# A change to a kernel

A Trainium2 kernel in raw Bass. Each change is traced through the code before it is run; then its result is given, and at the end why.

## The inputs

From the reference program:

~~~python
D_MODEL = 1024
BATCH = 1
SEQ = 512
DEPTH = 1
CHUNK = 64
Q_BLOCK = 128
ROPE_THETA = 10000.0
EPS = 1e-6
GN_EPS = 1e-5
NEG_BIG = -1e30
A_HEADS = 8
A_HEAD_DIM = 64
IDX_HEADS = 8
IDX_DIM = 64
TOPK_MAX = 256
A_WIDTH = A_HEADS * A_HEAD_DIM
R_HEADS = 4
R_QK_DIM = 128
R_V_DIM = 256
R_WIDTH = R_HEADS * R_V_DIM
D_FF = 2816
PLE_DIM = 256
IN_SPLITS = (
    A_HEADS * A_HEAD_DIM,
    A_HEAD_DIM,
    A_HEAD_DIM,
    IDX_HEADS * IDX_DIM,
    IDX_DIM,
    IDX_HEADS,
    R_HEADS * R_QK_DIM,
    R_HEADS * R_QK_DIM,
    R_HEADS * R_V_DIM,
    R_HEADS * R_V_DIM,
    D_MODEL,
    D_MODEL,
)
IN_WIDTH = sum(IN_SPLITS)
N_MIXERS = 4
NORM_EPS = 1e-6
GLA_HEADS = 4
GLA_DK = D_MODEL // 2
GLA_DV = D_MODEL
GLA_RANK = 16
GLA_TAU = 16.0
GLA_CHUNK = 64
GLA_IN = 2 * GLA_DK + 2 * GLA_DV + GLA_RANK
RWKV_HEAD = 64
RWKV_HEADS = D_MODEL // RWKV_HEAD
RWKV_DECAY_RANK = 64
RWKV_A_RANK = 64
RWKV_GATE_RANK = 128
RWKV_GN_EPS = 64e-5
RWKV_SHIFT_MIXES = 6
SB_HEADS = 16
def setup_inputs(seed=0):
    out = dict(first_inputs(seed))
    for name, value in second_inputs(seed + 1).items():
        if name != "x":
            out[name + "_2"] = value
    return out
def setup_inputs(seed=0):
    import zlib
    import numpy as np
    out = dict(_drawn_inputs(seed))
    spreads = {}
    factors = {'ffn1_norm': 3.48,
     'ret_gn': 4.979,
     'ffn2_norm': 3.613,
     'ple_norm': 31.231,
     'l0_gla_out_norm_2': 5.097,
     'l0_norm2_2': 4.155,
     'l0_ffn_conv_b_2': 4.284,
     'final_norm_2': 8.376}
    for name, (base, spread) in spreads.items():
        noise = np.random.default_rng([zlib.crc32(name.encode()), seed]).standard_normal(out[name].shape)
        drawn = base * np.exp(spread * noise) if base else spread * noise
        out[name] = jnp.asarray(drawn.astype(out[name].dtype))
    for name, factor in factors.items():
        out[name] = (out[name] * factor).astype(out[name].dtype)
    return out
~~~

## The kernel

This version passes the check below. Parts that the changes do not touch are left out, as marked.

~~~python
from contextlib import ExitStack
import numpy as np
import concourse.bass as bass
from concourse import mybir
F32 = mybir.dt.float32
F32R = mybir.dt.float32r
I32 = mybir.dt.int32
ALU = mybir.AluOpType
ACT = mybir.ActivationFunctionType
AX_X = mybir.AxisListType.X
P = 128
S = 512
NT = S // P
D = 1024
KD = D // P
FF = 2816
KF = FF // P
CHUNK = 64
# ... lines 19 to 22 left out
GVA = 256 + 16
R_HEADS, R_QK, R_V = 4, 128, 256
G_HEADS, G_DK, G_DV, G_RANK, G_TAU = 4, 128, 256, 16, 16.0
# ... lines 26 to 31 left out
BANKS = 4
# ... lines 33 to 47 left out
C_ID, C_MASK, C_INV_A, C_INV_R, C_SGN_A, C_SGN_R, NCONST = 0, P, P + CHUNK, P + CHUNK + 1, P + CHUNK + 2, P + CHUNK + 3, P + CHUNK + 4
# ... lines 49 to 66 left out
       ("rg", 2, 0), ("rsum", 1), ("rot", "rq", 2), ("topk", 3, 7),
       ("rg", 2, 1), ("rfin", 1), ("rot", "rk", 2),
       ("rv", 2), ("index", 2, 3), ("topk", 2, 0), ("rlo", 1),
       ("rq", 3), ("rscore", 2), ("index", 1, 0), ("topk", 2, 1),
       ("rk", 3), ("ry", 2), ("rsq", 2), ("index", 1, 1), ("topk", 2, 2), ("topk", 2, 3),
       ("rg", 3, 0), ("index", 1, 2),
       ("rg", 3, 1), ("rsum", 2), ("rot", "rq", 3), ("topk", 2, 4), ("index", 1, 3), ("rfin", 2),
       ("rot", "rk", 3), ("topk", 2, 5),
       ("aq", 0),
       ("rv", 3), ("rot", "aq", 0), ("topk", 2, 6), ("rlo", 2),
       ("aq", 1), ("rscore", 3), ("topk", 2, 7),
       ("aq", 2), ("ry", 3), ("rsq", 3), ("rot", "aq", 1), ("topk", 1, 0),
       ("aq", 3), ("rsum", 3), ("rot", "aq", 2), ("rfin", 3),
       ("gb", 0), ("gate", "gb", 0), ("rot", "aq", 3), ("rlo", 3), ("gate", "ga", 0), ("topk", 1, 1),
       ("ga", 0), ("logits", 3), ("topk", 1, 2), ("topk", 1, 3), ("topk", 1, 4),
       ("wb", 0), ("logits", 0), ("topk", 1, 5), ("probs", 3),
       ("gb", 1), ("attend", 3), ("gate", "gb", 1),
       ("wb", 1), ("logits", 2), ("topk", 1, 6), ("topk", 1, 7), ("probs", 0),
       ("gb", 2), ("attend", 0), ("gate", "gb", 2), ("probs", 2),
       ("wb", 2), ("attend", 2), ("logits", 1), ("probs", 1),
       ("gb", 3), ("attend", 1), ("gate", "gb", 3),
       ("wb", 3),
       ("wa", 0), ("mg", 0), ("ga", 1), ("gate", "ga", 1), ("mg", 1), ("ga", 2), ("gate", "ga", 2), ("wa", 2), ("mg", 2),
       ("ga", 3), ("gate", "ga", 3), ("mg", 3)]
for _m in range(4, KD):
# ... lines 92 to 98 stand in the diff
       ("gsc", 3), ("gt", 1), ("gr", 2), ("gkv", 3), ("gr", 3), ("gout", 3), ("gn", 2), ("gt", 2), ("gt", 3),
       ("gr", 4), ("res", 3), ("gr", 5), ("gn", 3), ("gt", 4), ("gt", 5), ("gr", 6), ("gt", 6), ("gr", 7),
       ("gt", 7)]
GLA += [("gwout", m) for m in range(KD)]
PROJECTS = {"avw": (1, 1), "rv": (2, 2), "rg": (1, 1), "kk": (1, 1), "iq": (1, 1), "rq": (1, 1), "rk": (1, 1),
            "aq": (1, 1), "attend": (0, 1), "wa": (1, 2), "ga": (1, 1), "gb": (1, 1), "wb": (1, 1), "wout": (1, 1),
            "pgate": (1, 1), "pproj": (1, 4), "gva": (3, 4), "alpha": (0, 4), "gk": (1, 1), "gq": (1, 1),
            "gv": (2, 2), "gr": (1, 1), "gout": (0, 2), "gwout": (1, 1)}
GATES = ("rg", "ga", "gb", "pgate", "gr")
ROPE = ("kk", "iq", "aq", "rq", "rk")
class Plan:
    def __init__(self):
        self.slabs = self.tiles = self.mids = 0
        self.release = []
        self.width = []
        self.first = {}
    def up(self, name):
        self.first[name] = (self.slabs, self.tiles)
        for _ in range(2 * KF):
            self.tiles += 1
            self.release.append(("tile", self.tiles))
            self.width.append(SLAB)
        self.slabs += 2 * KF
    def down(self, name):
        self.first[name] = (self.slabs, self.tiles)
# ... lines 124 to 132 left out
    def steps(self, name, steps):
        self.first[name] = (self.slabs, self.tiles)
        for step in steps:
# ... lines 136 to 138 left out
            for i in range(slabs):
                self.release.append(("tile", self.tiles))
                self.width.append({"avw": KD * AVW, "gva": min(3, KD - 3 * i) * GVA}.get(step[0], SLAB))
            self.slabs += slabs
def layer_program(nc, A, out):
    plan = Plan()
# ... lines 145 to 150 left out
    plan.steps("gla", GLA)
# ... lines 152 to 154 left out
    with ExitStack() as ctx:
        def sb(name, shape, dt=F32, on=ctx):
            return on.enter_context(nc.sbuf_tensor(name, shape, dt))
        def sem(name):
            return ctx.enter_context(nc.semaphore(name))
# ... lines 160 to 163 left out
        u_hi = sb("u_hi", [P, KD, S], F32R)
        u_lo = sb("u_lo", [P, KD, S], F32R)
# ... lines 166 to 168 left out
        rstd = sb("rstd", [P, S])
# ... lines 170 to 173 left out
        rstd_tok = sb("rstd_tok", [P, NT])
# ... lines 175 to 184 left out
        ident = consts[:, C_ID:C_ID + P]
# ... lines 186 to 215 left out
        with ExitStack() as region:
# ... lines 217 to 224 left out
            with ExitStack() as inner:
                gvt = sb("gvt", [P, 2, NT, G_DV], F32, inner)
# ... lines 227 to 230 left out
                gsc = sb("gsc", [P, NT, P], F32, inner)
                gst = sb("gst", [P, 7, G_DV], F32, inner)
                go = sb("go", [P, G_HEADS, NT, G_DV], F32, inner)
                walpha = sb("walpha", [P, 4 * P], F32, inner)
                alow_t = sb("alow_t", [P, S], F32, inner)
                alow_k = sb("alow_k", [P, NT, G_RANK], F32, inner)
        acc = ctx.enter_context(nc.psum_tensor("acc", [P, BANKS, S], F32))
        aux = ctx.enter_context(nc.psum_tensor("aux", [P, 4, S], F32))
        tok_ms, tok_out = aux[:, 0, 16:24], aux[:, 0, 32:40]
# ... lines 240 to 251 left out
        tile_done = sem("tile_done")
        tile_freed = sem("tile_freed")
# ... lines 254 to 259 left out
        diag_ready = sem("diag_ready")
        rstd_spread = sem("rstd_spread")
# ... lines 262 to 265 left out
        alow_turned = sem("alow_turned")
        alow_ready = sem("alow_ready")
# ... lines 268 to 332 left out
        gate_steps = [s[1:] if s[0] == "gate" else s for s in MIX + PLE_STEPS + GLA if s[0] in ("rg", "gate", "pgate", "gr")]
# ... lines 334 to 367 left out
        def state_bank(c):
            at = (c // 2) % 2 * G_DV
            return aux[:, c // 4 * 2 + c % 2, at:at + G_DV]
        def blk(b):
            return slice(b * P, (b + 1) * P)
# ... lines 373 to 376 left out
        def _(sp):
# ... lines 378 to 415 left out
            sp.wait_ge(tile_done, plan.first["mix"][1])
# ... lines 417 to 440 left out
            sp.wait_ge(tile_done, plan.first["ple"][1])
# ... lines 442 to 445 left out
            for i in range(3):
                load(gla0 + i, A["w_gva"][:, 3 * i * GVA:min(3 * i + 3, KD) * GVA])
# ... lines 448 to 459 left out
        def _(pool):
# ... lines 461 to 463 left out
            def lo_part(slot, width, count):
                pool.wait_ge(hi_ready, count)
                for at in range(0, width, SLAB // 2):
                    part = slice(at, min(at + SLAB // 2, width))
                    ins = pool.tensor_tensor(w_lo[:, slot, part], w_raw[:, slot, part], w_hi[:, slot, part].bitcast(F32), ALU.subtract)
# ... lines 469 to 528 left out
            for c in POOL_OUT:
                pool.tensor_tensor(h[:, c, :], h[:, c, :], rstd[:, :], ALU.mult).then_inc(out_pool, 1)
        @block.scalar
        def _(act):
# ... lines 533 to 538 left out
            def split_slabs(upto):
                while done[0] < min(upto, N):
                    n = done[0]
                    used = None
                    if n >= RING:
                        kind, count = plan.release[n - RING]
                        used = (tile_done if kind == "tile" else slab_used, count)
                    hi_part(n % RING, plan.width[n], load_count(n), used)
                    done[0] += 1
            def norm_chunk(k, c, gain, tile=None):
                if tile is not None:
                    act.wait_ge(tile_freed, tile + 1)
                if gain is not None:
                    act.activation(u_hi[:, c, :], h[:, c, :], ACT.Copy, scale=gain).then_inc(u_hi_ready, 1)
# ... lines 553 to 562 left out
            def ffn_up(f, name):
# ... lines 564 to 572 left out
                with act.Fori(0, rounds - 1) as i:
                    for b in range(2):
                        def ahead(j):
                            n = n0 + RING + j
                            hi_part(n % RING, SLAB, i * 16 + load_count(n), (tile_done, i * 4 + (t0 + j + 1)))
# ... lines 578 to 582 left out
            def conv_up(f, name):
# ... lines 584 to 606 left out
                with act.Fori(0, rounds) as i:
                    for p in (1, 2):
                        def ahead(j):
                            n = n0 + RING + j
                            hi_part(n % RING, SLAB, i * 16 + load_count(n), (tile_done, i * 4 + (t0 + j + 1)))
# ... lines 612 to 647 left out
            for c in range(KD):
                act.wait_ge(x_loaded[c], 16)
                act.activation(u_hi[:, c, :], h[:, c, :], ACT.Copy, scale=col("ffn1_norm", c)).then_inc(u_hi_ready, 1)
# ... lines 651 to 662 left out
            for step in MIX:
# ... lines 664 to 701 left out
                elif kind == "attend":
# ... lines 703 to 708 left out
                    act.activation(ya_hi[:, :, blk(b)], tmp[:, 0, :].rearrange("p (c q) -> p c q", c=4), ACT.Copy).then_inc(split_hi, 1)
# ... lines 710 to 722 left out
            def gla_hi(c):
# ... lines 724 to 726 left out
                act.activation(u_hi[:, c, :], h[:, c, :], ACT.Copy, scale=small[:, 48 + c:49 + c]).then_inc(u_hi_ready, 1)
# ... lines 728 to 750 left out
            act.dma_start(walpha[0:G_RANK, :], A["w_alpha"]).then_inc(ple_loaded, 16)
# ... lines 752 to 754 left out
            for step in GLA:
# ... lines 756 to 759 left out
                if kind == "alpha":
# ... lines 761 to 769 left out
                elif kind == "gpre":
# ... lines 771 to 778 left out
                elif kind == "gsc":
# ... lines 780 to 784 left out
                elif kind == "gout":
                    r = step[1]
                    for tt in range(NT):
# ... lines 788 to 790 left out
                        act.activation(sq[:, tt % 2, 0:G_DV], go[:, r, tt, :], ACT.Square,
                                       accum_out=head_sq[:, NT * r + tt:NT * r + tt + 1]).then_inc(go_sq, 1)
                    act.wait_ge(go_sq, NT * (r + 1))
                    act.activation(head_root[:, NT * r:NT * (r + 1)], head_sq[:, NT * r:NT * (r + 1)], ACT.Sqrt,
                                   bias=eps[:, 0:1], scale=1.0 / G_DV).then_inc(root_ready, 1)
# ... lines 796 to 809 left out
            act.activation(rstd[:, :], acc[:, 1, :], ACT.Copy).then_inc(rstd_copied, 1)
        @block.vector
        def _(dve):
            step_no = [0]
            def link(ins):
                step_no[0] += 1
                ins.then_inc(dve_step, 1)
                dve.wait_ge(dve_step, step_no[0])
# ... lines 818 to 825 left out
            def u_lo_chunk(k, c, gain):
                dve.wait_ge(u_hi_ready, KD * k + c + 1)
                dve.scalar_tensor_tensor(u_lo[:, c, :], h[:, c, :], gain, u_hi[:, c, :].bitcast(F32),
# ... lines 829 to 835 left out
            def inverse_root(dst, ms, scale, epsilon, x, root):
                link(dve.tensor_scalar(x, ms, scale, epsilon, ALU.mult, ALU.add))
                return newton(dst, x, root)
            def newton(dst, x, root):
                link(dve.reciprocal(root, root))
                link(dve.tensor_tensor(x, x, root, ALU.mult))
                link(dve.tensor_tensor(x, x, root, ALU.mult))
                link(dve.tensor_scalar(x, x, -0.5, 1.5, ALU.mult, ALU.add))
                return dve.tensor_tensor(dst, x, root, ALU.mult)
            def rstd_of_norm(roots, count):
                dve.wait_ge(root_ready, roots)
                inverse_root(rstd[:, :], aux[:, 0, :], 1.0 / D, NORM_EPS, sq[:, 0, :], sq[:, 1, :]).then_inc(rstd_ready, 1)
                dve.wait_ge(rstd_ready, count)
            def spread_diag(i, tok):
                return dve.tensor_tensor(sq[:, i, :].rearrange("p (a b) -> p a b", a=NT), ident.unsqueeze(1).to_broadcast([P, NT, P]),
                                         tok.unsqueeze(2).to_broadcast([P, NT, P]), ALU.mult)
            def rstd_by_token(roots, count, k):
                dve.wait_ge(root_ready, roots)
                link(inverse_root(tok_out[:, 0:NT], aux[:, 0, 0:NT], 1.0 / D, NORM_EPS, tok_ms[:, 0:NT], tok_root[:, 0:NT]))
                spread_diag(0, tok_out[:, 0:NT]).then_inc(diag_ready, 1)
                dve.tensor_copy(rstd_tok[:, :], tok_out[:, 0:NT])
                dve.wait_ge(rstd_spread, SPREAD.index(k) + 1)
                dve.tensor_copy(rstd[:, :], aux[:, 1, :]).then_inc(rstd_ready, 1)
                dve.wait_ge(rstd_ready, count)
            def ffn_up(f, name):
                t0 = plan.first[name][1]
                with dve.Fori(0, KF // 2) as i:
                    for b in range(2):
                        dve.wait_ge(tile_done, i * 4 + (t0 + 2 * b + 1))
                        dve.tensor_tensor(gate_t[:, b, :], acc[:, (t0 + 2 * b) % BANKS, :], rstd[:, :], ALU.mult).then_inc(tile_freed, 1)
                        dve.wait_ge(tile_done, i * 4 + (t0 + 2 * b + 2))
                        dve.tensor_tensor(up_t[:, b, :], acc[:, (t0 + 2 * b + 1) % BANKS, :], rstd[:, :], ALU.mult).then_inc(tile_freed, 1)
# ... lines 868 to 873 left out
            def conv_up(f, name):
# ... lines 875 to 879 left out
                def evict(part, i2, p):
                    c = 2 * p + part
                    dve.wait_ge(tile_done, i2 * 2 + (t0 + c + 1))
                    if p:
                        dve.wait_ge(conv_done, i2 * 2 + (c - 1))
                    dve.tensor_tensor((z_gate, z_up)[part][:, 2:2 + S], acc[:, (t0 + c) % BANKS, :], rstd[:, :], ALU.mult).then_inc(tile_freed, 1)
# ... lines 886 to 917 left out
            def table(i):
                inv, quarter = TABLES[i][:2]
                angle, turns = gate_t[:, 1, :], rstd[:, :]
# ... lines 921 to 925 left out
                link(dve.tensor_scalar(angle, gate_t[:, 0, :].bitcast(I32), consts[:, inv:inv + 1], None, ALU.mult))
                link(dve.tensor_scalar(turns.bitcast(I32), angle, 1.0 / TWO_PI, quarter, ALU.mult, ALU.add))
                link(dve.tensor_copy(turns, turns.bitcast(I32)))
                for part in (PI_A, PI_B, PI_C):
                    link(dve.scalar_tensor_tensor(angle, turns, -part, angle, ALU.mult, ALU.add))
                link(dve.tensor_scalar(angle, angle, quarter * TWO_PI, PI_MAX, ALU.add, ALU.min))
                dve.tensor_scalar(angle, angle, -PI_MAX, None, ALU.max).then_inc(angle_ready, 1)
            def ffn_down(name, k, gain, half):
                t0 = plan.first[name][1]
                for m in range(KD):
                    dve.wait_ge(tile_done, t0 + m + 1)
                    dve.scalar_tensor_tensor(h[:, m, :], acc[:, (t0 + m) % BANKS, :], half, h[:, m, :],
# ... lines 938 to 956 left out
            link(dve.tensor_copy(sin_r[:, :], up_t[:, 1, :]))
            for step in MIX:
                kind = step[0]
                n, t = plan.first[step]
                bank = acc[:, t % BANKS, :]
                if kind in PROJECTS:
                    dve.wait_ge(tile_done, t + 1)
                if kind == "avw":
                    dve.tensor_tensor(y_sq[0:AVW, 0, :], bank[0:AVW, :], rstd[0:AVW, :], ALU.mult).then_inc(tile_freed, 1)
                elif kind == "avt":
                    dve.wait_ge(avt_done, 1)
                    link(dve.tensor_copy(avt[:, :, :], aux[:, 3, 0:NT * AVW].rearrange("p (a b) -> p a b", a=NT)))
                    dve.tensor_scalar(avt[:, :, A_DIM:AVW], avt[:, :, A_DIM:AVW], A_HEADS ** -0.5, None, ALU.mult).then_inc(avt_ready, 1)
                    dve.wait_ge(avt_ready, 1)
                elif kind == "rv":
                    v = rv[:, step[1] % 2, :, :]
                    for i in range(2):
                        dve.wait_ge(tile_done, t + i + 1)
                        part = v[:, 2 * i:2 * i + 2, :]
                        dve.tensor_tensor(part, acc[:, (t + i) % BANKS, :].rearrange("p (a b) -> p a b", a=2),
                                          rstd_tok[:, 2 * i:2 * i + 2].unsqueeze(2).to_broadcast([P, 2, R_V]), ALU.mult).then_inc(tile_freed, 1)
                        dve.wait_ge(tile_freed, t + i + 1)
                        mean = v_mean[:, 4 * (step[1] % 2) + 2 * i:4 * (step[1] % 2) + 2 * i + 2]
                        link(dve.reduce_sum(mean, part, AX_X))
                        dve.tensor_scalar(mean, mean, -1.0 / R_V, None, ALU.mult).then_inc(mean_ready, 1)
                elif kind in ("rg", "ga", "gb"):
# ... lines 983 to 985 left out
                    dve.tensor_tensor(buf, bank, rstd[:, :], ALU.mult).then_inc(tile_freed, 1)
                elif kind in ROPE:
# ... lines 988 to 990 left out
                    dve.tensor_tensor(gate_t[:, z % 2, :], bank, rstd[:, :], ALU.mult).then_inc(tile_freed, 1)
# ... lines 992 to 1004 left out
                elif kind == "topk":
# ... lines 1006 to 1008 left out
                    if step[2] == 0:
                        dve.wait_ge(idx_added, index_units[b] + A_HEADS)
                        link(dve.memset(score[0:CHUNK, nk - CHUNK:nk], NEG_BIG))
                    for _ in range(TOPK // 8 // TOPK_STEPS):
                        link(dve.max(top8, score))
                        link(dve.match_replace(score, top8, score, TAKEN))
                    if step[2] == TOPK_STEPS - 1:
                        link(dve.tensor_scalar(score, score, TAKEN, NEG_BIG, ALU.not_equal, ALU.mult))
# ... lines 1017 to 1029 left out
                elif kind == "rfin":
                    r = step[1]
                    dve.wait_ge(root_ready, 3 + r)
                    link(newton(ssum[:, :], y_sq[:, 0, :], y_sq[:, 1, :]))
# ... lines 1034 to 1040 left out
                elif kind == "logits":
                    b, i = step[1], nth(logit_steps, step)
                    nk = (b + 1) * P
                    if b == 0:
                        link(dve.memset(bias[:, 0:P], 0.0))
                        link(dve.memset(bias[0:CHUNK, CHUNK:P], NEG_BIG))
# ... lines 1047 to 1057 left out
                elif kind == "probs":
# ... lines 1059 to 1062 left out
                    link(dve.reciprocal(row_inv[:, at:at + 8], row_sum[:, at:at + 8]))
                    for hd in range(A_HEADS):
                        dve.tensor_scalar(probs_of(b, hd), probs_of(b, hd), row_inv[:, at + hd:at + hd + 1], None, ALU.mult).then_inc(p_ready, 1)
                elif kind == "attend":
                    b = step[1]
                    dve.tensor_copy(tmp[:, 0, :], bank).then_inc(tile_freed, 1)
                    dve.wait_ge(tile_freed, t + 1)
                    lo_part(step, 0, ya_lo[:, :, blk(b)], tmp[:, 0, :].rearrange("p (c q) -> p c q", c=4), ya_hi[:, :, blk(b)])
                elif kind == "wa":
                    if step[1]:
                        dve.wait_ge(split_ready, nth(lo_steps, (("mg", step[1] - 1), 0)) + 1)
                    for i in range(2):
                        dve.wait_ge(tile_done, t + i + 1)
                        dve.tensor_copy(gate_t[:, i, :], acc[:, (t + i) % BANKS, :]).then_inc(tile_freed, 1)
                elif kind == "wb":
                    dve.wait_ge(gate_act, gates_before(("gb", step[1])) + 1)
                    dve.tensor_tensor(branch_b[step[1] % 4], bank, up_t[:, 1, :], ALU.mult).then_inc(tile_freed, 1)
                elif kind == "mg":
# ... lines 1081 to 1084 left out
                    link(dve.tensor_tensor(x, x, up_t[:, 0, :], ALU.mult))
                    dve.tensor_tensor(x, x, branch_b[m % 4], ALU.add).then_inc(split_in, 1)
                    lo_part(step, 0, mg_lo[:, m, :], x, mg_hi[:, m, :])
                elif kind == "wout":
                    m = step[1]
                    dve.tensor_tensor(h[:, m, :], bank, h[:, m, :], ALU.add).then_inc(tile_freed, 1)
# ... lines 1091 to 1094 left out
            link(dve.tensor_tensor(small[:, 48:48 + KD], cols[:, COL["final_norm"]:COL["final_norm"] + KD],
                                   cols[:, COL["l0_norm1"]:COL["l0_norm1"] + KD], ALU.mult))
            link(dve.tensor_tensor(gain_sq, cols[:, COL["final_norm"]:COL["final_norm"] + KD],
# ... lines 1098 to 1103 left out
            def ple_add(m):
                dve.wait_ge(gate_act, gates_before(("pgate", m)) + 1)
                gate = aux[:, 2 + m % 2, :]
                link(dve.tensor_tensor(gate, gate, proj[:, m, :], ALU.mult))
                dve.tensor_tensor(h[:, m, :], h[:, m, :], gate, ALU.add).then_inc(h_updated, 1)
            def gla_lo(c):
                dve.wait_ge(u_hi_ready, KD * 4 + c + 1)
                dve.scalar_tensor_tensor(u_lo[:, c, :], h[:, c, :], small[:, 48 + c:49 + c], u_hi[:, c, :].bitcast(F32),
# ... lines 1112 to 1122 left out
            for step in PLE_STEPS:
                n, t = plan.first[step]
                if step[0] == "pgate":
# ... lines 1126 to 1129 left out
                    dve.wait_ge(tile_done, t + 1)
                    dve.tensor_tensor(gate_t[:, m % 2, :], acc[:, t % BANKS, :], rstd[:, :], ALU.mult).then_inc(tile_freed, 1)
                    if 2 < m < KD - 1:
                        ple_squares(m - 1)
                    if m == KD - 1:
                        gla_lo(KD - 3)
                    if m >= 2:
                        ple_add(m)
                else:
                    for i in range(4):
                        dve.wait_ge(tile_done, t + i + 1)
                        dve.tensor_copy(proj[:, 4 * step[1] + i, :], acc[:, (t + i) % BANKS, :]).then_inc(tile_freed, 1)
                    if step[1] == 1:
                        dve.wait_ge(tile_freed, t + 4)
                        ple_add(0)
                        ple_add(1)
                        ple_squares(0)
                        ple_squares(1)
            gla_lo(KD - 2)
            gla_lo(KD - 1)
            ple_squares(KD - 2)
            ple_squares(KD - 1)
            dve.wait_ge(stat_done, 9)
            x_tok, a_tok = tok_ms[:, 0:NT], tok_ms[:, NT:2 * NT]
            link(dve.tensor_scalar(a_tok, aux[:, 0, 0:NT], 1.0 / D, NORM_EPS, ALU.mult, ALU.add))
            link(dve.tensor_scalar(small[:, 12:12 + NT], a_tok, NORM_EPS, None, ALU.mult))
            dve.scalar_tensor_tensor(x_tok, aux[:, 0, NT:2 * NT], 1.0 / D, small[:, 12:12 + NT], ALU.mult, ALU.add).then_inc(ms2_ready, 1)
            dve.wait_ge(root_ready, 10)
            link(newton(tok_out, tok_ms, tok_root))
            spread_diag(0, tok_out[:, 0:NT])
# ... lines 1160 to 1167 stand in the diff
                bank = acc[:, t % BANKS, :]
# ... lines 1169 to 1186 stand in the diff
                        dve.tensor_scalar(gcum[:, c, :], acc[:, (t + c) % BANKS, :], col("b_alpha", c), None, ALU.add).then_inc(tile_freed, 1)
                    dve.memset(gsc[:, :, :], 0.0)
                elif kind == "cum":
                    for c in range(G_HEADS):
                        dve.wait_ge(al_ln, 2 * G_HEADS + c + 1)
                        link(dve.scalar_tensor_tensor(tmp[:, c, :], gcum[:, c, :], 0.0, tmp[:, c, :], ALU.min, ALU.subtract))
                        dve.tensor_tensor_scan(gcum[:, c, :], keep[:, :], tmp[:, c, :], 0.0, ALU.mult, ALU.add).then_inc(al_ready, 1)
                elif kind == "res":
                    for c in (2 * step[1], 2 * step[1] + 1):
                        dve.scalar_tensor_tensor(h[:, c, :], h[:, c, :], col("final_norm", c), gres, ALU.mult, ALU.mult)
                elif kind in ("gk", "gq"):
                    dve.tensor_tensor(gkq[:, 1 if kind == "gq" else 0, :], bank, rstd[:, :], ALU.mult).then_inc(tile_freed, 1)
                elif kind == "gv":
                    for i in range(2):
                        dve.wait_ge(tile_done, t + i + 1)
                        dve.tensor_tensor(gvt[:, step[1] % 2, 2 * i:2 * i + 2, :], acc[:, (t + i) % BANKS, :].rearrange("p (a b) -> p a b", a=2),
                                          rstd_tok[:, 2 * i:2 * i + 2].unsqueeze(2).to_broadcast([P, 2, G_DV]), ALU.mult).then_inc(tile_freed, 1)
                elif kind == "gpre":
                    r = step[1]
                    cum = gcum[:, r, :].rearrange("p (n c) -> p n c", c=CHUNK)
                    dve.wait_ge(al_ready, G_HEADS)
                    dve.tensor_tensor(up_t[:, 0, :].rearrange("p (n c) -> p n c", c=CHUNK), cum[:, :, CHUNK - 1:CHUNK].to_broadcast([P, S // CHUNK, CHUNK]),
                                      cum, ALU.subtract).then_inc(gd_ready, 1)
                    dve.wait_ge(tile_freed, plan.first[("gq", r)][1] + 1)
# ... lines 1211 to 1215 left out
                elif kind == "gsc":
                    r = step[1]
                    dve.wait_ge(gs_done, r + 1)
                    for e in range(2):
                        rows = slice(e * CHUNK, (e + 1) * CHUNK)
                        link(dve.tensor_scalar(gsc[rows, :, rows], aux[rows, 2, 0:NT * CHUNK].rearrange("p (a b) -> p a b", a=NT),
                                               -SCORE_MAX, SCORE_MAX, ALU.max, ALU.min))
                        ins = dve.tensor_tensor(gsc[rows, :, rows], gsc[rows, :, rows], consts[rows, C_MASK:C_MASK + CHUNK].unsqueeze(1).to_broadcast([CHUNK, NT, CHUNK]), ALU.mult)
                    ins.then_inc(gsc_ready, 1)
                elif kind == "gkv":
                    r = step[1]
                    for n in range(7):
# ... lines 1228 to 1231 left out
                        else:
                            end = n * CHUNK + CHUNK - 1
                            dve.wait_ge(gst_ready, 7 * r + n)
                            dve.scalar_tensor_tensor(gst[:, n, :], gst[:, n - 1, :], gate_t[:, 0, end:end + 1], kv, ALU.mult, ALU.add).then_inc(gst_ready, 1)
                elif kind == "gout":
                    r = step[1]
                    for i in range(2):
                        dve.wait_ge(tile_done, t + i + 1)
                        dve.tensor_copy(go[:, r, 2 * i:2 * i + 2, :], acc[:, (t + i) % BANKS, :].rearrange("p (a b) -> p a b", a=2)).then_inc(tile_freed, 1)
                elif kind == "gn":
# ... lines 1242 to 1244 left out
                    link(inverse_root(head_rstd[:, four], head_sq[:, four], 1.0 / G_DV, NORM_EPS, head_x[:, four], head_root[:, four]))
# ... lines 1246 to 1248 left out
                elif kind == "gr":
                    if step[1] == 0:
                        dve.wait_ge(gqk_ready, G_HEADS)
                    dve.tensor_tensor(gkq[:, step[1] % 2, :], bank, rstd[:, :], ALU.mult).then_inc(tile_freed, 1)
# ... lines 1253 to 1259 left out
                elif kind == "gwout":
                    m = step[1]
                    dve.tensor_tensor(h[:, m, :], bank, h[:, m, :], ALU.add).then_inc(tile_freed, 1)
# ... lines 1263 to 1267 left out
            link(dve.tensor_scalar(small[:, 8:8 + NT], aux[:, :, 0], 1.0 / D, NORM_EPS, ALU.mult, ALU.add))
            link(newton(rstd_tok[:, :], small[:, 8:8 + NT], small[:, 0:NT]))
            dve.tensor_tensor(diag.rearrange("p (a b) -> p a b", a=NT), ident.unsqueeze(1).to_broadcast([P, NT, P]),
                              rstd_tok[:, :].unsqueeze(2).to_broadcast([P, NT, P]), ALU.mult).then_inc(out_diag, 1)
            dve.wait_ge(out_spread, 1)
            for c in OUT_ORDER:
                if c not in POOL_OUT:
                    dve.scalar_tensor_tensor(h[:, c, :], h[:, c, :], col("final_norm_2", c), acc[:, 0, :], ALU.mult, ALU.mult).then_inc(out_ready, 1)
        @block.tensor
        def _(pe):
            free_when = {}
            def claim(bank):
                if bank in free_when:
                    pe.wait_ge(*free_when[bank])
            def slabs_ready(n):
                pe.wait_ge(lo_ready, n + 1)
            def free_bank(t):
                if t >= BANKS:
                    pe.wait_ge(tile_freed, t - BANKS + 1)
                return acc[:, t % BANKS, :]
# ... lines 1288 to 1292 left out
            def sums(k):
                pe.wait_ge(sq_added, SQ[k + 1])
                claim(0)
                if k in SPREAD:
                    for i, total in enumerate((ssum, ssum2) if k == 4 else (ssum,)):
                        for tt in range(NT):
                            last = pe.matmul(aux[:, 0, i * NT + tt:i * NT + tt + 1], total[:, blk(tt)], ones[:, 0:1], start=True, stop=True)
# ... lines 1300 to 1302 left out
                for bank in range(3):
                    free_when[bank] = (rstd_ready, k + 1)
            def spread(k):
                pe.wait_ge(diag_ready, SPREAD.index(k) + 1)
                for i in range(2 if k == 4 else 1):
                    last = pe.matmul(aux[:, 1 + i, :], ones[:, :], sq[:, i, :], start=True, stop=True)
                last.then_inc(rstd_spread, 1)
            def fm_tile(t, blocks, x_hi, x_lo, ready=None, between=None, used=None):
                o = free_bank(t)
                seen = None
                for k, (n, b) in enumerate(blocks):
                    if n != seen:
                        slabs_ready(n)
                        seen = n
                    if ready is not None:
                        pe.wait_ge(*ready(k))
                    if between is not None and k == 6:
                        between()
                    last = mm3(o, (n % RING, blk(b)), x_hi[:, k, :], x_lo[:, k, :], k == 0, k == len(blocks) - 1)
                    if used is not None and k < KD - 1:
                        last.then_inc(used, 1)
                last.then_inc(tile_done, 1)
            def final_sums():
                pe.wait_ge(sq_added, SQ[7] - 1)
                for tt in range(NT):
                    pe.matmul(aux[:, tt, 0:1], ssum[:, blk(tt)], ones[:, 0:1], start=True, stop=False)
                pe.wait_ge(sq_ready, SQ[7])
                for tt in range(NT):
                    last = pe.matmul(aux[:, tt, 0:1], sq[:, (SQ[7] - 1) % 2, blk(tt)], ones[:, 0:1], start=False, stop=True)
# ... lines 1332 to 1334 left out
                for i in range(2):
                    pe.matmul(acc[:, i, :], ones[:, :], diag, start=True, stop=True).then_inc(out_spread, 1)
            def token_tiles(t, n, width, per_tile, per_slab, between=None):
                for i in range(NT // per_tile):
                    free_bank(t + i)
                    for tt in range(i * per_tile, (i + 1) * per_tile):
                        if between is not None and tt in between:
                            between[tt]()
                        o = acc[:, (t + i) % BANKS, (tt % per_tile) * width:(tt % per_tile + 1) * width]
                        for k in range(KD):
# ... lines 1345 to 1347 left out
                            pe.matmul(o, u_lo[:, k, blk(tt)], w_hi[:, slot, columns], start=k == 0, stop=False)
                            pe.matmul(o, u_hi[:, k, blk(tt)], w_lo[:, slot, columns], start=False, stop=False)
                            last = pe.matmul(o, u_hi[:, k, blk(tt)], w_hi[:, slot, columns], start=False, stop=k == KD - 1)
                    last.then_inc(tile_done, 1)
            def ffn_up(k, name):
                n0, t0 = plan.first[name]
                for j in range(RING):
                    fm_tile(t0 + j, [(n0 + j, b) for b in range(KD)], u_hi, u_lo, (lambda c: (u_ready, KD * k + c + 1)) if j == 0 else None)
                    if j == (1 if k == 0 else 0):
                        sums(k)
                with pe.Fori(1, 2 * KF // RING) as i:
                    for j in range(RING):
                        pe.wait_ge(lo_ready, i * RING + (n0 + j + 1))
                        pe.wait_ge(tile_freed, i * RING + (t0 + j - BANKS + 1))
                        for b in range(KD):
                            last = mm3(acc[:, (t0 + j) % BANKS, :], ((n0 + j) % RING, blk(b)), u_hi[:, b, :], u_lo[:, b, :], b == 0, b == KD - 1)
                        last.then_inc(tile_done, 1)
            def ffn_down(f, name):
                n0, t0 = plan.first[name]
                with pe.Fori(0, 2) as i:
                    for m in range(4):
                        o = acc[:, (t0 + m) % BANKS, :]
                        pe.wait_ge(tile_freed, i * 4 + (t0 + m - BANKS + 1))
                        for k in range(KF):
# ... lines 1372 to 1376 left out
                            last = mm3(o, ((n0 + j) % RING, blk(k % 8)), hid_hi[:, k, :], hid_lo[:, k, :], k == 0, k == KF - 1)
                            if k % 8 == 7:
                                last.then_inc(slab_used, 1)
                        last.then_inc(tile_done, 1)
# ... lines 1381 to 1384 left out
            for step in MIX:
                kind = step[0]
                n, t = plan.first[step]
                if step == MIX[0]:
                    fm_tile(t, [(n, b) for b in range(KD)], u_hi, u_lo, lambda c: (u_ready, KD + c + 1))
                    sums(1)
                elif kind == "avw":
                    o = free_bank(t)
                    slabs_ready(n)
                    for k in range(KD):
                        if k == 6:
                            spread(1)
                        last = mm3(o[0:AVW, :], (n % RING, slice(k * AVW, (k + 1) * AVW)), u_hi[:, k, :], u_lo[:, k, :], k == 0, k == KD - 1)
                    last.then_inc(tile_done, 1)
                elif kind == "avt":
                    pe.wait_ge(tile_freed, plan.first[("avw",)][1] + 1)
                    pe.wait_ge(consts_loaded, 16)
                    claim(3)
                    for tt in range(NT):
                        last = pe.transpose(aux[:, 3, tt * AVW:(tt + 1) * AVW], y_sq[0:AVW, 0, blk(tt)], ident[0:AVW, 0:AVW])
                    last.then_inc(avt_done, 1)
                    free_when[3] = (avt_ready, 1)
                elif kind == "rv":
                    token_tiles(t, n, R_V, 2, 4)
                elif kind in ("rg", "kk", "iq", "rq", "rk", "aq", "ga", "gb"):
                    fm_tile(t, [(n, b) for b in range(KD)], u_hi, u_lo)
                elif kind == "index":
# ... lines 1412 to 1415 left out
                    for hd in range(2 * step[2], 2 * step[2] + 2):
                        j = index_units[b] + hd
                        rows = slice(64 * (hd % 2), 64 * (hd % 2) + 64)
                        claim(2 + j % 2)
                        pe.matmul(aux[:, 2 + j % 2, 0:nk], q8[rows, hd // 2, blk(b)], ikd[rows, 0:nk], start=True, stop=True).then_inc(idx_scored, 1)
                        free_when[2 + j % 2] = (idx_relu, j + 1)
                elif kind == "rscore":
                    r = step[1]
                    pe.wait_ge(rope_ready, nth(rope_steps, ("rk", r)) + 1)
                    for jt in range(NT):
                        nq = S - jt * P
                        claim(2 + jt % 2)
                        pe.matmul(aux[:, 2 + jt % 2, 0:nq], rqk[:, 1, blk(jt)], rqk[:, 0, jt * P:S], start=True, stop=True).then_inc(rs_done, 1)
                        free_when[2 + jt % 2] = (rw_ready, NT * r + jt + 1)
                elif kind == "ry":
                    r = step[1]
                    pe.wait_ge(rv_ready, 2 * r + 2)
                    claim(0)
                    claim(1)
                    for jt in range(NT):
                        pe.wait_ge(rw_ready, NT * r + jt + 1)
                        nq = S - jt * P
                        for half in range(2):
                            last = pe.matmul(aux[:, half, jt * P:S], rv[:, r % 2, jt, blk(half)], wts[:, wts_at[jt]:wts_at[jt] + nq],
                                             start=jt == 0, stop=jt == NT - 1)
                    last.then_inc(ry_done, 1)
                    free_when[0] = (ry_freed, 2 * r + 1)
                    free_when[1] = (ry_freed, 2 * r + 2)
                elif kind == "rsum":
                    r = step[1]
                    pe.wait_ge(ry_sum, r + 1)
                    claim(2)
                    pe.matmul(aux[:, 2, :], ones[:, :], ssum[:, :], start=True, stop=True).then_inc(stat_done, 1)
                    free_when[2] = (var_ready, r + 1)
                elif kind == "logits":
# ... lines 1451 to 1453 left out
                    for hd in range(A_HEADS):
                        j = A_HEADS * i + hd
                        rows = slice(64 * (hd % 2), 64 * (hd % 2) + 64)
                        claim(2 + j % 2)
                        pe.matmul(aux[:, 2 + j % 2, 0:nk], q8[rows, hd // 2, blk(b)], akd[rows, 0:nk], start=True, stop=True).then_inc(lg_done, 1)
                        free_when[2 + j % 2] = (lg_read, j + 1)
                elif kind == "attend":
# ... lines 1461 to 1463 left out
                    def turn(g):
                        parity, kt = groups[g]
                        claim((base + g) % 2)
                        if parity == 0 and kt == 0:
                            pe.wait_ge(p_ready, A_HEADS * (nth(attend_steps, step) + 1))
                        for i in range(4):
                            last = pe.transpose(aux[:, (base + g) % 2, blk(i)], probs_of(b, 2 * i + parity)[:, blk(kt)], ident)
                        last.then_inc(pt_done, 1)
                        free_when[(base + g) % 2] = (pt_ready, base + g + 1)
# ... lines 1473 to 1477 left out
                        pe.wait_ge(pt_ready, base + g + 1)
                        last = pe.matmul(o[64 * parity:64 * parity + 64, :], avt[:, kt, 0:A_DIM], pt[:, (base + g) % 2, :],
                                         start=kt == 0, stop=kt == b)
                    last.then_inc(tile_done, 1)
                elif kind == "wa":
                    pe.wait_ge(split_ready, nth(lo_steps, (("attend", 1), 0)) + 1)
                    for i in range(2):
                        fm_tile(t + i, [(n, 4 * i + b) for b in range(4)], ya_hi, ya_lo)
                elif kind == "wb":
                    pe.wait_ge(yr_ready, KD)
                    fm_tile(t, [(n, b) for b in range(KD)], yr_hi, yr_lo)
                elif kind == "wout":
                    fm_tile(t, [(n, b) for b in range(KD)], mg_hi, mg_lo,
                            (lambda c: (split_ready, nth(lo_steps, (("mg", c), 0)) + 1)) if step[1] == 0 else None)
            ffn_up(2, "up2")
            ffn_down(1, "down2")
            for step in PLE_STEPS:
                n, t = plan.first[step]
                if step[0] == "pgate":
                    fm_tile(t, [(n, b) for b in range(KD)], u_hi, u_lo, (lambda c: (u_ready, KD * 3 + c + 1)) if step[1] == 0 else None,
                            (lambda: spread(3)) if step[1] == 1 else None, u_used if step[1] == KD - 1 else None)
                    if step[1] == 0:
                        sums(3)
                else:
# ... lines 1502 to 1507 stand in the diff
                if kind == "gva":
# ... lines 1509 to 1518 stand in the diff
                            o = acc[:, (t + tt) % BANKS, 0:GVA]
                            if tt == 0:
                                pe.wait_ge(u_ready, KD * 4 + k + 1)
                            pe.matmul(o, u_lo[:, k, blk(tt)], w_hi[:, slot, columns], start=k == 0, stop=False)
                            pe.matmul(o, u_hi[:, k, blk(tt)], w_lo[:, slot, columns], start=False, stop=False)
# ... lines 1524 to 1536 stand in the diff
                    for c in range(G_HEADS):
                        free_bank(t + c)
                        pe.matmul(acc[:, (t + c) % BANKS, :], walpha[0:G_RANK, blk(c)], alow_t[0:G_RANK, :], start=True, stop=True).then_inc(tile_done, 1)
# ... lines 1540 to 1546 stand in the diff
                    claim(3)
                    for tt in range(NT):
                        last = pe.transpose(aux[:, 3, blk(tt)], up_t[:, 1, blk(tt)], ident)
                    last.then_inc(gke_done, 1)
                    free_when[3] = (gke_ready, r + 1)
                    claim(2)
                    for tt in range(NT):
                        for e in range(2):
                            tok = slice(tt * P + e * CHUNK, tt * P + (e + 1) * CHUNK)
                            last = pe.matmul(aux[e * CHUNK:(e + 1) * CHUNK, 2, tt * CHUNK:(tt + 1) * CHUNK], gki[:, tok], gqd[:, tok], start=True, stop=True)
                    last.then_inc(gs_done, 1)
                    free_when[2] = (gsc_ready, r + 1)
                elif kind == "gkv":
                    r = step[1]
                    pe.wait_ge(gke_ready, r + 1)
                    pe.wait_ge(tile_freed, plan.first[("gv", r)][1] + 2 if r else plan.first[("gva", 0)][1] + NT)
                    for c in range(7):
                        tt, rows = c // 2, slice((c % 2) * CHUNK, (c % 2 + 1) * CHUNK)
                        bank = c // 4 * 2 + c % 2
                        if c in (0, 1, 4, 5):
                            claim(bank)
                        pe.matmul(state_bank(c), gket[rows, tt, :], gvt[rows, r % 2, tt, :], start=True, stop=True).then_inc(gkv_done, 1)
                        free_when[bank] = (gst_ready, 7 * r + c + 1)
                elif kind == "gout":
                    r = step[1]
                    pe.wait_ge(gsc_ready, r + 1)
                    for tt in range(NT):
                        if tt % 2 == 0:
                            free_bank(t + tt // 2)
                        o = acc[:, (t + tt // 2) % BANKS, (tt % 2) * G_DV:(tt % 2 + 1) * G_DV]
                        last = pe.matmul(o, gsc[:, tt, :], gvt[:, r % 2, tt, :], start=True, stop=True)
                        for e in range(2):
                            c = 2 * tt + e
                            if c:
                                pe.wait_ge(gst_ready, 7 * r + c)
                                last = pe.matmul(o[e * CHUNK:(e + 1) * CHUNK, :], gqd[:, c * CHUNK:(c + 1) * CHUNK], gst[:, c - 1, :],
                                                 start=False, stop=True, skip_group_check=True)
                        if tt % 2:
                            last.then_inc(tile_done, 1)
                elif kind == "gt":
                    c = step[1]
                    pe.wait_ge(gon_ready, c // 2 + 1)
                    claim(2 + c % 2)
                    for tt in range(NT):
                        last = pe.transpose(aux[:, 2 + c % 2, blk(tt)], go[:, c // 2, tt, blk(c % 2)], ident)
                    last.then_inc(gt_done, 1)
                    free_when[2 + c % 2] = (split_in, nth(made_steps, (step, 0)) + 1)
                elif kind == "gwout":
                    fm_tile(t, [(n, b) for b in range(KD)], gy_hi, gy_lo,
# ... lines 1596 to 1609 left out
def _shape_constants():
# ... lines 1611 to 1613 left out
    consts[:, C_MASK:C_MASK + CHUNK] = (p % CHUNK)[:, None] <= np.arange(CHUNK)[None, :]
# ... lines 1615 to 1621 left out
    seen = (i >= P) | (j < (i // CHUNK + 1) * CHUNK)
    decay = np.exp(log_gamma[:, None, None] * np.abs(i - j)) * seen * R_QK ** -0.5
    return consts, decay.astype(np.float32)
def kernel(**inputs):
# ... lines 1626 to 1641 left out
    for step in MIX:
        kind = step[0]
# ... lines 1644 to 1649 left out
        elif kind in tiles:
            mix.append(tiles[kind][step[1] if len(step) > 1 else 0])
    g_in = a["l0_gla_w_in_2"]
    gq, gk, gv, gr, glow = (g_in[:, i:j] for i, j in ((0, 512), (512, 1024), (1024, 2048), (2048, 3072), (3072, 3088)))
    gt = {"gq": _blocks(gq), "gk": _blocks(gk), "gr": _blocks(gr), "gwout": _blocks(a["l0_gla_w_out_2"])}
    gla = []
    for step in GLA:
        if step[0] == "gv":
            gla += list(_halves(gv[:, step[1] * G_DV:(step[1] + 1) * G_DV]))
        elif step[0] in gt:
# ... lines 1660 to 1672 left out
    arrays = {
# ... lines 1674 to 1686 left out
        "w_gva": _moving(np.concatenate([gv[:, 0:G_DV], glow], 1)),
# ... lines 1688 to 1702 left out
~~~

## The check

Each version is built for the chip and then run in the instruction-level simulator with its race detector on. The run must end, and the outputs must be finite and agree with the reference within bounds. A version can fail by a data race, a semaphore race, a deadlock, NaN or inf, wrong values, a read of memory that it has not written, or a refusal by the build. The simulator fills memory that was never written with NaN and refuses most reads of bytes that still belong to an earlier tile.

## Change 1, to the kernel above

~~~diff
--- before.py
+++ after.py
@@ -92,7 +92,7 @@
     MIX += [("gb", _m), ("gate", "gb", _m), ("wb", _m), ("ga", _m), ("gate", "ga", _m)] + ([("wa", _m)] if _m % 2 == 0 else []) + [("mg", _m)]
 MIX += [("wout", m) for m in range(KD)]
 PLE_STEPS = [("pgate", 0), ("pgate", 1), ("pproj", 0), ("pproj", 1)] + [("pgate", m) for m in range(2, KD)]
-GLA = [("gva", 0), ("gk", 0), ("alt",), ("gq", 0), ("alpha",), ("cum",), ("gpre", 0), ("gv", 1), ("gsc", 0),
+GLA = [("gva", 0), ("gk", 0), ("alpha",), ("gq", 0), ("cum",), ("gpre", 0), ("gv", 1), ("gsc", 0),
        ("res", 0), ("gk", 1), ("gkv", 0), ("gq", 1), ("gout", 0), ("gpre", 1), ("gv", 2), ("gsc", 1), ("res", 1),
        ("gk", 2), ("gkv", 1), ("gq", 2), ("gout", 1), ("gn", 0), ("gpre", 2), ("gv", 3), ("gsc", 2), ("res", 2),
        ("gk", 3), ("gkv", 2), ("gq", 3), ("gout", 2), ("gn", 1), ("gpre", 3), ("gr", 0), ("gr", 1), ("gt", 0),
@@ -1160,8 +1160,6 @@
             spread_diag(1, tok_out[:, NT:2 * NT]).then_inc(diag_ready, 1)
             dve.tensor_copy(rstd_tok[:, :], tok_out[:, 0:NT])
             keep = ssum
-            link(dve.memset(keep[:, :], 1.0))
-            link(dve.memset(keep[:, 0:S:CHUNK], 0.0))
             for step in GLA:
                 kind = step[0]
                 n, t = plan.first[step]
@@ -1169,18 +1167,19 @@
                 if kind in PROJECTS:
                     dve.wait_ge(tile_done, t + 1)
                 if kind == "gva":
-                    dve.wait_ge(rstd_spread, 3)
-                    link(dve.tensor_copy(rstd[:, :], aux[:, 1, :]))
                     for tt in range(NT):
                         bank = acc[:, (t + tt) % BANKS, :]
                         dve.wait_ge(tile_done, t + tt + 1)
-                        dve.tensor_scalar(gvt[:, 0, tt, :], bank[:, 0:G_DV], rstd_tok[:, tt:tt + 1], None, ALU.mult)
-                        dve.tensor_scalar(alow_k[:, tt, :], bank[:, G_DV:GVA], rstd_tok[:, tt:tt + 1], None, ALU.mult).then_inc(tile_freed, 1)
+                        dve.tensor_scalar(alow_k[:, tt, :], bank[:, G_DV:GVA], rstd_tok[:, tt:tt + 1], None, ALU.mult)
+                        dve.tensor_scalar(gvt[:, 0, tt, :], bank[:, 0:G_DV], rstd_tok[:, tt:tt + 1], None, ALU.mult).then_inc(tile_freed, 1)
+                    dve.wait_ge(alow_turned, 1)
+                    dve.tensor_copy(alow_t[0:G_RANK, :], aux[0:G_RANK, 3, :]).then_inc(alow_ready, 1)
+                    dve.wait_ge(rstd_spread, 3)
+                    link(dve.tensor_copy(rstd[:, :], aux[:, 1, :]))
                     dve.tensor_copy(gres, aux[:, 2, :]).then_inc(rstd_ready, 1)
                     dve.wait_ge(rstd_ready, 5)
-                elif kind == "alt":
-                    dve.wait_ge(alow_turned, 1)
-                    dve.tensor_copy(alow_t[0:G_RANK, :], aux[0:G_RANK, 3, :]).then_inc(alow_ready, 1)
+                    link(dve.memset(keep[:, :], 1.0))
+                    link(dve.memset(keep[:, 0:S:CHUNK], 0.0))
                 elif kind == "alpha":
                     for c in range(G_HEADS):
                         dve.wait_ge(tile_done, t + c + 1)
@@ -1502,6 +1501,13 @@
                     pe.wait_ge(hid_ready, 2 * KF + 2)
                     for i in range(4):
                         fm_tile(t + i, [(n, 2 * i), (n, 2 * i + 1)], p_hi, p_lo)
+            def turn_alow():
+                pe.wait_ge(tile_freed, plan.first[("gva", 0)][1] + NT)
+                for tt in range(NT):
+                    last = pe.transpose(aux[0:G_RANK, 3, blk(tt)], alow_k[:, tt, :], ident)
+                last.then_inc(alow_turned, 1)
+                free_when[3] = (alow_ready, 1)
+                spread(4)
             for step in GLA:
                 kind = step[0]
                 n, t = plan.first[step]
@@ -1509,10 +1515,8 @@
                     for k in range(KD):
                         slot, columns = (n + k // 3) % RING, slice(k % 3 * GVA, (k % 3 + 1) * GVA)
                         slabs_ready(n + k // 3)
-                        if k == 2:
+                        if k == 6:
                             sums(4)
-                        if k == 6:
-                            spread(4)
                         for tt in range(NT):
                             if k == 0:
                                 free_bank(t + tt)
@@ -1524,13 +1528,6 @@
                             last = pe.matmul(o, u_hi[:, k, blk(tt)], w_hi[:, slot, columns], start=False, stop=k == KD - 1)
                             if k == KD - 1:
                                 last.then_inc(tile_done, 1)
-                elif kind == "alt":
-                    pe.wait_ge(tile_freed, plan.first[("gva", 0)][1] + NT)
-                    claim(3)
-                    for tt in range(NT):
-                        last = pe.transpose(aux[0:G_RANK, 3, blk(tt)], alow_k[:, tt, :], ident)
-                    last.then_inc(alow_turned, 1)
-                    free_when[3] = (alow_ready, 1)
                 elif kind == "alpha":
                     pe.wait_ge(alow_ready, 1)
                     pe.wait_ge(ple_loaded, 32)
@@ -1540,7 +1537,7 @@
                 elif kind == "gv":
                     token_tiles(t, n, G_DV, 2, 4)
                 elif kind in ("gk", "gq", "gr"):
-                    fm_tile(t, [(n, b) for b in range(KD)], u_hi, u_lo)
+                    fm_tile(t, [(n, b) for b in range(KD)], u_hi, u_lo, None, turn_alow if step == ("gk", 0) else None)
                 elif kind == "gsc":
                     r = step[1]
                     pe.wait_ge(gqk_ready, r + 1)
~~~

### Trace

1. Hunks in order.
   - `GLA`: `("alt",)` is dropped and `("alpha",)` moves ahead of `("gq", 0)`. This touches tile numbers and `acc` banks.
   - DVE prologue: two linked memsets of `keep` (which is `ssum`) are removed after `tensor_copy(rstd_tok)`.
   - DVE `gva`: the linked copy to `rstd` moves behind the evictions. The two evicting writes swap order, so `tile_freed` rides on the `gvt` write. The `alow_t` copy is folded in, and the `keep` memsets come last.
   - PE: new `turn_alow` (transposes into `aux` bank 3, then `spread(4)`), without `claim(3)`.
   - PE `gva`: `sums(4)` moves from k=2 to k=6, and `spread(4)` leaves the step.
   - PE `alt` branch removed.
   - PE `gk`/`gq`/`gr`: `between=turn_alow` for `("gk", 0)`.

2. `GLA` numbering. Let gva start at tile T. It has 4 tiles (T..T+3), gk 0 is T+4, alpha is now T+5..T+8 and gq 0 is T+9. Both sides take t from `plan.first`. `PROJECTS["alpha"]` is (0, 4), so the slab order remains gva, gk 0, gq 0 and the weight stream is unchanged. On PE, `free_bank(T+5)` waits `tile_freed` T+2, which comes from the gva evictions, and `free_bank(T+8)` waits T+5, which is gk 0's eviction. DVE evicts gk 0 before it enters alpha. Closed for counts. The ScalarE alpha lines are left out.

3. Does moving `sums(4)` to k=6 deadlock? It waits `sq_added` for `SQ[5]`. Those squares come from the PLE phase and the `ple_squares` calls before DVE's `dve.wait_ge(stat_done, 9)`. None of the visible ones needs a gva tile. PE's matmuls at k<6 need `u_ready` of KD*4+k+1 and the slabs. The free banks for T..T+3 need the evictions of pgate 4 to 7, which DVE issues before the `stat_done` wait. PE therefore reaches k=6 and DVE passes.

4. Do the gva tiles and `turn_alow` wait on each other? PE in gk 0 at k=6 waits `tile_freed` at T+4, given by DVE's fourth `gvt` write. DVE's evictions need `tile_done` T+1..T+4, given at k=7 of gva, before gk 0 starts. DVE then waits `alow_turned` 1, which PE gives inside gk 0. DVE then waits `rstd_spread` 3, given by `spread(4)`, which needs `diag_ready`; `spread_diag(1, ...)` raised that before GLA. PE then finishes gk 0 (k=6 and 7), and DVE evicts it with the new `rstd`. No cycle.

5. Bank 3 without `claim(3)`: who touched it last? `ple_add(m)` uses `aux[:, 2 + m % 2, :]`, so m=7 is the last visible user, reading on DVE. `turn_alow` waits `tile_freed` T+4 from a later DVE instruction, and ple_add(7) is followed by linked DVE instructions whose waits have passed by then. VectorE is strict FIFO by the Trainium skill's PSUM page. The transposes come after that read. `free_when[3] = (alow_ready, 1)` guards the later `claim(3)` in the code after `gqk_ready`. Closed.

6. `spread(4)` writes `aux` banks 1 and 2 while DVE may be copying `aux[0:G_RANK, 3, :]`. These are different banks, so no collision. It reads `sq[:, 0]` and `sq[:, 1]`, written by the two `spread_diag` calls; the visible later writer of `sq` is the ScalarE `gout` Square, far behind. Bank 2's last visible PLE use, m=6, is also before `diag_ready`. Closed on the visible lines.

7. `keep` is `ssum`. `sums(4)` reads `ssum`, and DVE waits `stat_done` 9 before any memset. Both memsets are linked before `cum` reads `keep` in `tensor_tensor_scan`. Closed.

8. Swapped evictions: is `alow_k` complete when PE transposes it? The increment is on `gvt`, the next DVE instruction after `alow_k`. The VectorE page says the next operation does not start until the pipe empties, and the queue is FIFO, so the increment on the later write comes after the earlier one. PE's `turn_alow` waits for all four. `gvt`, which `gkv` reads, now carries the increment itself. Closed.

9. What did the removed `link` calls order? The prologue now reads `spread_diag(1, ...).then_inc(diag_ready, 1)`, then `dve.tensor_copy(rstd_tok[:, :], tok_out[:, 0:NT])`, then `keep = ssum`, then the loop. The copy carries no increment. Before the change, three linked instructions followed it: two memsets and the copy to `rstd`. Each `link` increments `dve_step` and waits for it, so the `rstd_tok` write had finished before the first `rstd_tok[:, tt:tt + 1]` read.

10. What stands between the copy and its first reader now? The first GLA step is `("gva", 0)`: `dve.wait_ge(tile_done, t + 1)`, the same wait again for tt=0, then `dve.tensor_scalar(alow_k[:, 0, :], bank[:, G_DV:GVA], rstd_tok[:, 0:1], None, ALU.mult)`. The reader is the very next DVE datapath instruction after the writer, with `rstd_tok` as its per-partition scalar.

11. Can the `tile_done` wait order it indirectly? That would need PE to have waited on something raised after the `rstd_tok` copy finished. PE raises `tile_done` T+1 at k=7 of gva. Its last waits are `sums(4)` at k=6 (`sq_added`), the slabs and `u_ready`; all are upstream of `stat_done` 9, hence of the copy. `spread(4)`, with its `diag_ready` wait, has left gva, and `diag_ready` is raised before the copy anyway. No edge exists.

12. Does DVE program order suffice? The Trainium skill's VectorE page states that the DRAIN does not make a same-engine read-after-write safe. Its measured case is this one: a [P,1] statistic used as the next operation's scalar operand is read stale when no semaphore stands between. The FIFO of step 8 orders completions, not a read against the preceding write. The kernel treats such pairs likewise: `newton` links every intermediate result, and `rv` waits `tile_freed` before its `reduce_sum`. The `rstd_tok` pair is therefore an unordered write and read of SBUF.

13. Remaining places: the copies to `rstd` and `gres` are covered by `link` and by `dve.wait_ge(rstd_ready, 5)`. `alow_t` is read by PE after `alow_ready`. `turn_alow` lands on the `between` parameter, called once at k=6, since gk 0 has eight blocks. No fault there.

14. Weighing: one fault is found, and it is present on every schedule: the `rstd_tok` copy is read by the next DVE instruction with no completion wait. No deadlock or build refusal is visible ahead of it. A race detector that follows semaphores should report it before any values are compared. The forecast is a data race on `rstd_tok`.

Verdict before the run: it fails with a data race (chance of passing: 6 in 100).

### Result

The version failed with a data race.

~~~text
RaceCondition: Single-core race (core 0)
READ(rstd_tok) without proper synchronization with prior op WRITE(rstd_tok) which is DVE instruction #807, but this READ is only synchronized with DVE instructions through #804.
Prior Instruction I-4550 : DVE TensorCopy out=[dt.float32@rstd_tok_set:[[4, 128], [1, 4]]] in=[dt.float32@aux_set+32:[[2048, 128], [1, 4]]] 
Current Instruction I-4553 : DVE TensorScalarPtr wait:S[tile_done]>=199 out=[dt.float32@alow_k_set:[[64, 128], [1, 16]]] in=[dt.float32@acc_set+1280:[[2048, 128], [1, 16]], dt.float32@rstd_tok_set:[[4, 128], [1, 1]]] op0=AluOpType.mult reverse0=False op1=AluOpType.bypass reverse1=False apply_transpose=False is_tensor_scalar_addr=False is_scalar_tensor_tensor=False is_tensor_tensor_scan=False negate_second_output=False 
~~~

## Trying a fix

Steps 9 to 12 found this fault. WRITE(rstd_tok), DVE #807 (I-4550), is the bare `tensor_copy`; the READ, I-4553, is the first `alow_k` eviction, waiting `tile_done` 199 but synchronized only through #804. A `link` on the copy supplies the missing completion wait.

~~~diff
--- before.py
+++ after.py
@@ -1159,5 +1159,5 @@
             spread_diag(0, tok_out[:, 0:NT])
             spread_diag(1, tok_out[:, NT:2 * NT]).then_inc(diag_ready, 1)
-            dve.tensor_copy(rstd_tok[:, :], tok_out[:, 0:NT])
+            link(dve.tensor_copy(rstd_tok[:, :], tok_out[:, 0:NT]))
             keep = ssum
             for step in GLA:
~~~

`link` makes DVE wait for the copy's own `dve_step` increment before any gva eviction reads `rstd_tok`, for all four tiles. The wait depends on DVE alone and `step_no` keeps the count, so it adds no cycle. The reader's wait on `tile_done` 199 shows PE's k=6 `sums(4)` is not where it stopped. The remaining risk is a later fault in `turn_alow` or in the left-out ScalarE alpha lines. A pass is likely. Chance of passing: 88 in 100.

The patched version passed the check.

The run confirms that the missing completion wait was the fault and that no second failure showed behind it; the patched version was not run on a chip. The patch cures the fault. It keeps the whole change and gives up only letting the next VectorE instruction follow the copy without waiting. The like copy in `rstd_by_token` needs no mending: a counted copy and a `rstd_ready` wait follow it.

## Why change 1 failed

The rule is the VectorE page's: the DRAIN does not make a same-engine read-after-write safe; a `[P,1]` statistic used by the next op as its scalar operand was read stale on trn2. Before the change, the linked `keep` memsets and the linked `rstd` copy stood in between and protected the pair. A chip can be harmed, though here DVE may idle at `tile_done` long enough to hide it (not run).

The trace in hindsight. The forecast was right. Steps 9 to 12 decided it.

Step 8 leans on "the next operation does not start until the pipe empties", where the same page says a next op that is not held starts earlier; FIFO order and the patched version, which keeps that write order and passed, support its conclusion.

Steps 2, 3, 5 and 6 rested partly on left-out lines. The pass settles the doubts on deadlock, on banks 2 and 3 and on `sq` for the simulator.

To carry over. When linked instructions are removed or moved on VectorE, check each earlier unlinked write they followed: a wait from which its completion, or that of a later VectorE instruction, follows, or an explicit drain, must stand before its first reader on the same engine, above all where that reader takes it as a `[P,1]` scalar operand.
